# A change to a kernel

A Trainium2 kernel in raw Bass. Each change is traced through the code before it is run; then its result is given, and at the end why.

## The inputs

From the reference program:

~~~python
D_MODEL = 1024
BATCH = 1
SEQ = 256
DEPTH = 2
D_MIX = D_MODEL
N_GROUPS = 4
GROUP_WIDTH = D_MIX // N_GROUPS
HEAD_DIM = 64
N_HEADS_GROUP = GROUP_WIDTH // HEAD_DIM
CONF_KERNEL = 31
SHORT_KERNEL = 3
FFN_KERNEL = 3
D_FF = 2816
BLOCK_Q = 128
RET_CHUNK = 128
ROPE_BASE = 10000.0
NORM_EPS = 1e-6
N_IN_SLICES = 12
D_IN = N_IN_SLICES * GROUP_WIDTH
DEPTH_2 = 1
GRID_W = 64
CTX_LEN = 256
NH_M = 4
DQK_M = D_MODEL // 8
DV_M = D_MODEL // 4
MLSTM_CHUNK = 128
NH_D = 8
DH_D = D_MODEL // 16
Q_BLOCK = 128
N_EXPERTS = 32
TOP_K = 4
D_FF_2 = D_MODEL
SWIGLU_LIMIT = 7.0
SWIGLU_ALPHA = 1.702
EXPERT_BLOCK = 128
SPLIT_SIZES = (NH_M * DQK_M, NH_M * DQK_M, NH_M * DV_M, 4 * NH_M, NH_M * DV_M,
               NH_D * 2 * DH_D, NH_D * 2 * DH_D, NH_D * 2 * DH_D, D_MODEL, D_MODEL)
IN_COLS = sum(SPLIT_SIZES)
_drawn_inputs = setup_inputs
def setup_inputs(seed=0):
    out = dict(first_inputs(seed))
    for name, value in second_inputs(seed + 1).items():
        if name != "x":
            out[name + "_2"] = value
    return out
def setup_inputs(seed=0):
    import zlib
    import numpy as np
    out = dict(_drawn_inputs(seed))
    spreads = {}
    factors = {'conf_ln_b': 4.476,
     'ctx_2': 2.887,
     'ada_b_2': 4.112,
     'norm1_g_2': 8.0,
     'norm2_g_2': 6.953,
     'mlstm_gate_b_2': 2.72,
     'mlstm_norm_g_2': 8.0,
     'diff_lambda_2': 8.0,
     'diff_norm_g_2': 8.0,
     'router_b_2': 8.0,
     'exp_b1_2': 28.921,
     'exp_b2_2': 64.0,
     'final_norm_g_2': 8.979}
    for name, (base, spread) in spreads.items():
        noise = np.random.default_rng([zlib.crc32(name.encode()), seed]).standard_normal(out[name].shape)
        drawn = base * np.exp(spread * noise) if base else spread * noise
        out[name] = jnp.asarray(drawn.astype(out[name].dtype))
    for name, factor in factors.items():
        out[name] = (out[name] * factor).astype(out[name].dtype)
    return out
~~~

## The kernel

This version passes the check below. Parts that the changes do not touch are left out, as marked.

~~~python
from contextlib import ExitStack
import numpy as np
import concourse.bass as bass
from concourse import mybir
F32 = mybir.dt.float32
F32R = mybir.dt.float32r
ALU = mybir.AluOpType
ACT = mybir.ActivationFunctionType
AX = mybir.AxisListType.X
P = 128
T = 256
TT = T // P
D = 1024
KC = D // P
# ... lines 15 to 19 left out
SC_K = 3
# ... lines 21 to 23 left out
EPS = 1e-6
SCALE = HD ** -0.5
WORK = 21600
XHAT_AT = 2526
# ... lines 28 to 34 stand in the diff
DIAG = 384
COL_MIX_PRE = 0
COL_CONF_W = COL_MIX_PRE + KC
COL_CONF_B = COL_CONF_W + 2 * CONF_K
COL_CONF_LG = COL_CONF_B + 2
COL_CONF_LB = COL_CONF_LG + 2
COL_SC_W = COL_CONF_LB + 2
COL_FFN_PRE = COL_SC_W + 2 * SC_K
COL_FFN_W = COL_FFN_PRE + KC
# ... lines 44 to 115 left out
S = ST * P
NHD, DHD = 8, 64
N_EXP, TOP_K = 32, 4
# ... lines 119 to 131 left out
def shape_constants2():
# ... lines 133 to 143 left out
    first = (d % (2 * nf)) < nf
# ... lines 145 to 177 left out
def cond_column(chunk):
    part_, k = divmod(chunk, KC)
# ... lines 180 to 236 left out
    if key in MOE_WHERE:
        b, n = MOE_WHERE[key]
        return b, l * MOE_FILLS[b] + (DEPTH * LAYER_FILLS[b] + B2_FILLS[b] + n)
    if key in B2_WHERE:
# ... lines 241 to 244 left out
def build_program(nc, w, out):
    with ExitStack() as ctx:
        def sb(name, n, p=P):
            return ctx.enter_context(nc.sbuf_tensor(name, [p, n], F32))
        def sem(name):
            return ctx.enter_context(nc.semaphore(name))
        psum = ctx.enter_context(nc.psum_tensor("psum", [P, 8, 512], F32))
# ... lines 252 to 288 left out
        xhat = part(TT * D, TT, D)
# ... lines 290 to 392 left out
        b1_rows, b1_split = (f(CAT_AT + 2048, 2 * D) for f in (at, split_at))
        b1_high = split_at(CAT_AT, 2 * D)
        b2_rows = g_rows[:, 0, :]
# ... lines 396 to 399 left out
        xgT = at(mid, KC * P, KC, P)
        pick = at(mid + 1024, TT * P, TT, P)
# ... lines 402 to 433 left out
        modT = tiny(64, 32, 2)
        scale1, shift1 = tiny(16, 2, KC), tiny(16, 2, KC)
        scale2 = tiny(KC)
# ... lines 437 to 454 left out
        filled = [sem(f"bank{b}_filled") for b in range(8)]
        evacuated = [sem(f"bank{b}_evacuated") for b in range(8)]
        half_loaded = [sem(f"half_slot{s}_loaded") for s in range(RING)]
        expert_loaded = [sem(f"expert_slot{s}_loaded") for s in range(PAIR_RING)]
        hT_high_ready, w_high_ready, w_split, unit_used, product_ready, ff_high_ready, c_loaded = (
            sem(n) for n in ("hT_high_ready", "weights_high_ready", "weights_split", "unit_used", "ff_product_ready",
                             "ff_high_ready", "c_loaded"))
        slot_free = sem("slot_free")
        const_loaded, mix_cols_loaded, mix_rows_loaded, ffn_par_loaded = (
            sem(n) for n in ("const_loaded", "mix_columns_loaded", "mix_rows_loaded", "ffn_par_loaded"))
        x_tile_loaded = [sem(f"x_tile{t}_loaded") for t in range(TT)]
        zeros_ready, tables_loaded = sem("zeros_ready"), sem("tables_loaded")
        x_ready, half_squared, ctx_rms_ready = sem("x_ready"), sem("half_row_squared"), sem("ctx_rms_ready")
        act_step, dve_step = sem("act_step"), sem("dve_step")
        rms_ready, xhat_tile_ready, xhat_ready = (sem(n) for n in ("rms_ready", "xhat_tile_ready", "xhat_ready"))
        x_tile_ready, head_rms_ready = sem("x_tile_ready"), sem("head_rms_ready")
        sb_abs, sb_log, sb_soft, sb_attn = (
            sem(n) for n in ("sb_abs_ready", "sb_log_ready", "sb_soft_ready", "sb_attn_ready"))
        rq_ready, rk_ready, ret_var_ready, ret_std_ready, ret_ready = (
            sem(n) for n in ("rq_ready", "rk_ready", "ret_var_ready", "ret_std_ready", "ret_ready"))
        conf_ready, conf_sq_ready, conf_normed, conf_cat = (
            sem(n) for n in ("conf_conv_ready", "conf_sq_ready", "conf_normed", "conf_cat_ready"))
        sc_cat = sem("sc_cat_ready")
        tap_ready, silu_ready, ff_ready = (sem(n) for n in ("first_tap_ready", "silu_ready", "ff_ready"))
        out_stored = sem("out_stored")
# ... lines 480 to 483 left out
        (early_loaded, ctx_loaded, g_bias_loaded, norm_row_loaded, late_loaded, siluc_ready, scale1_ready, ctx_hat_ready,
         gate_abs_ready, gate_log_ready, gate_ready, cummax_ready, m_neg_ready, decay_exp_ready,
         h_ready, h_normed, lam_sum_ready, lam_exp_ready, qk_ready, row_max_ready, probs_ready,
         attn_ready, b_normed, y_ready) = (sem(n) for n in names)
        pairs_step, mask_ready, exp_ready, gates_ready, passes_ready = (
            sem(n) for n in ("pairs_step", "chosen_ready", "exp_ready", "expert_gates_ready", "passes_ready"))
        picks_ready, sig_ready, hidden_ready, combined, out_ready = (
            sem(n) for n in ("picks_ready", "glu_sigmoid_ready", "hidden_ready", "pair_combined", "out_ready"))
        expert_slot_free, b1_loaded, b2_loaded = sem("expert_slot_free"), sem("b1_rows_loaded"), sem("b2_rows_loaded")
        out_high_ready, out_split_ready = sem("w_out_high_ready"), sem("w_out_split_ready")
        cat_high_ready, cat_split_ready = sem("cat_high_ready"), sem("cat_split_ready")
        third_part_loaded = sem("third_slot_part_loaded")
        b1_high_ready, b1_split_ready = sem("b1_high_ready"), sem("b1_split_ready")
        L2 = DEPTH
        x_half_ready, router_ready = sem("x_half_ready"), sem("router_ready")
        b2_scaled, first_pick_ready = sem("b2_scaled"), sem("first_pick_ready")
        last_half_loaded, last_rows_loaded = [sem(f"last_slot{n}_half_loaded") for n in (2, 3, 4)], [sem(f"last_slot5_row{k}_loaded") for k in range(3)]
# ... lines 501 to 506 stand in the diff
        ab_high_ready, y_high_ready, y_split_ready = sem("ab_high_ready"), sem("y_high_ready"), sem("y_split_ready")
        ctx_high_ready, ctx_u_ready, mod2_ready = (sem(n) for n in ("ctx_high_ready", "ctx_u_ready", "second_modulation_ready"))
        cond_loaded, cond_done = [sem(f"cond_chunk{b}_loaded") for b in (0, 1)], sem("cond_chunk_done")
# ... lines 510 to 513 left out
        def bank_of(key):
            return earlier_fills(key, 0)[0]
        def fill(pe, key, l):
            b, n = earlier_fills(key, l)
            pe.wait_ge(evacuated[b], n + 1)
            return psum[:, b, :]
        def take(eng, key, l):
            b, n = earlier_fills(key, l)
            eng.wait_ge(filled[b], n + 1)
            return psum[:, b, :]
        def after_evacuation(eng, key, l):
            b, n = earlier_fills(key, l)
            eng.wait_ge(evacuated[b], n + 2)
# ... lines 527 to 535 left out
        def after_unit(eng, n, l):
# ... lines 537 to 539 left out
            else:
                eng.wait_ge(unit_used, l * UNITS_INSIDE + sum(item_of_layer_unit(i) is None for i in range(n + 1)))
        def unit_weights(n, v):
# ... lines 543 to 546 left out
            if v is not None:
# ... lines 548 to 558 left out
        def after_unit2(eng, n):
# ... lines 560 to 562 left out
            else:
                eng.wait_ge(unit_used, DEPTH * UNITS_INSIDE + sum(item_of_unit(i) is None for i in range(n + 1)))
# ... lines 565 to 632 left out
        def expert_slot(pe, it, odd, n, wait=True):
# ... lines 634 to 663 left out
        def load_mixer_columns(eng, l):
            eng.dma_start(cols[:, 0:COL_FFN_PRE], w["cols"][l][:, 0:COL_FFN_PRE]).then_inc(mix_cols_loaded, 16)
# ... lines 666 to 668 left out
        def load_ffn_parameters(eng, l):
            eng.dma_start(cols[:, COL_FFN_PRE:N_COLS], w["cols"][l][:, COL_FFN_PRE:N_COLS]).then_inc(ffn_par_loaded, 16)
            eng.dma_start(ffn_row, w["norm_ffn_post"][l:l + 1, :].partition_broadcast(P)).then_inc(ffn_par_loaded, 16)
# ... lines 672 to 675 left out
        def _(sp):
            def load_slot(l, n):
# ... lines 678 to 690 left out
                for h in (0, 1):
# ... lines 692 to 697 left out
                    elif l:
# ... lines 699 to 701 left out
            def load_cond():
                i = n_cond[0]
                n_cond[0] += 1
                to, loaded, _ = cond_place(i)
                if i:
                    sp.wait_ge(cond_done, i if i <= 16 else i - 1)
                sp.dma_start(to, w["ada_wT_2"][COND_CHUNKS[i]]).then_inc(loaded, 16)
# ... lines 709 to 734 left out
            def pair(it, j, odd, part=None):
                for n, (kind, q) in enumerate(PAIR_SLOTS):
                    src = w["exp_w1_2" if kind == "w1" else "exp_w2_2"][j, q]
                    to = expert_place(n, odd)
                    loaded = expert_loaded[place_of(n, odd)]
                    if part == "first" and n == 2:
                        sp.wait_ge(w_split, DEPTH * len(UNITS) + len(B2_UNITS) - 4)
                        sp.dma_start(to[:, 0:2 * HALF], src[:, 0:2 * HALF]).then_inc(third_part_loaded, 16)
                        sp.wait_ge(w_split, DEPTH * len(UNITS) + len(B2_UNITS))
                        sp.dma_start(to[:, 2 * HALF:], src[:, 2 * HALF:]).then_inc(loaded, 16)
                        continue
                    elif part == "first" and n == 4:
                        sp.wait_ge(x_summed, 1)
                        sp.wait_ge(xhat_ready, 2 * L2 + 2)
                        sp.dma_start(early_rows[1][:, :], w["exp_w2_2"][0, 1, :, 3 * D:5 * D]).then_inc(early_rows_loaded[1], 16)
                        rows = lambda k: slice(2 * D * k, 2 * D * (k + 1))
                        for k in range(3):
                            sp.wait_ge(first_rows_free, k + 1)
                            sp.dma_start(to[:, rows(k)], src[:, rows(k)]).then_inc(first_rows_loaded, 16)
                        sp.wait_ge(expert_slot_free, 6 * it + (n + 1))
                        sp.dma_start(to[:, rows(3)], src[:, rows(3)]).then_inc(loaded, 16)
                        continue
                    elif part == "first" and n == 5:
                        sp.wait_ge(first_rows_free, 4)
                        sp.dma_start(to[:, 0:3 * D], src[:, 5 * D:]).then_inc(loaded, 16)
                        continue
                    elif part == "second" and n in (0, 1, 2, 4):
                        sp.wait_ge(first_halves_free, min(n, 3) + 1)
                        sp.dma_start(to[:, 0:2 * HALF], src[:, 0:2 * HALF]).then_inc(second_halves_loaded[n], 16)
                        sp.wait_ge(expert_slot_free, 6 * it + (n + 1))
                        sp.dma_start(to[:, 2 * HALF:], src[:, 2 * HALF:]).then_inc(loaded, 16)
                        continue
                    elif part == "second" and n == 3:
                        sp.dma_start(to[:, 3 * D:], src[:, 3 * D:]).then_inc(second_tail_loaded, 16)
                        take(sp, ("OUT", 1), 0)
                        sp.dma_start(to[:, 0:3 * D], src[:, 0:3 * D]).then_inc(loaded, 16)
                        continue
                    else:
                        sp.wait_ge(expert_slot_free, 6 * it + (n + 1))
                    if part == "last" and n in (2, 3, 4):
                        sp.dma_start(to[:, 0:2 * HALF], src[:, 0:2 * HALF]).then_inc(last_half_loaded[n - 2], 16)
                        sp.dma_start(to[:, 2 * HALF:], src[:, 2 * HALF:]).then_inc(loaded, 16)
                    elif part == "last" and n == 5:
                        for k in range(4):
                            rows = slice(2 * D * k, 2 * D * (k + 1))
                            sp.dma_start(to[:, rows], src[:, rows]).then_inc(last_rows_loaded[k] if k < 3 else loaded, 16)
                    else:
                        sp.dma_start(to, src).then_inc(loaded, 16)
# ... lines 783 to 785 left out
            for i in range(4):
# ... lines 787 to 789 left out
                sp.dma_start(out[t * P:(t + 1) * P, cut], xhat[:, t, cut]).then_inc(out_stored, 16)
            sp.wait_ge(out_stored, 64)
        @block.gpsimd
        def _(pool):
# ... lines 794 to 800 left out
            for dst, src in ((flatten(gate_w), w["gate_w_2"]),
# ... lines 802 to 806 left out
                pool.dma_start(dst, src).then_inc(early_loaded, 16)
            for i, c0 in enumerate((2 * D, 5 * D)):
# ... lines 809 to 811 left out
            pool.wait_ge(h_normed, 1)
            pool.dma_start(norm_row, w["diff_norm_g_2"].rearrange("l a b -> l (a b)").partition_broadcast(P)
                           ).then_inc(norm_row_loaded, 16)
            after_evacuation(pool, ("O", NHD - 1), L2)
            for dst, src in ((router_w, w["router_w_2"][0].rearrange("(k p) e -> p k e", p=P)),
                             (final_row, w["final_norm_g_2"].partition_broadcast(P))):
                pool.dma_start(dst, src).then_inc(late_loaded, 16)
            pool.wait_ge(x_tile_ready, 1)
            pool.wait_ge(x_ready, 1)
            for part_ in (0, 1):
                pool.dma_start(b1_rows[N_EXP * part_:N_EXP * (part_ + 1), :], w["exp_b1_2"][0]).then_inc(b1_loaded, 16)
            pool.dma_start(b2_rows[0:N_EXP, :], w["exp_b2_2"][0]).then_inc(b2_loaded, 16)
        @block.scalar
        def _(act):
            n_step, n_squared = [0], [0]
            def step(ins, l):
                n_step[0] += 1
                ins.then_inc(act_step, 1)
                act.wait_ge(act_step, n_step[0])
            def flat(v):
                return v.rearrange("p a b -> p (a b)")
            def rms_of(rows, l, before, squares_out=xhat):
# ... lines 834 to 851 left out
            def square_of_bank(key, l, t, half):
                half_square(take(act, (key, 2 * t + half), l), t, half, l)
            def square_of_sum(key, l, t, half):
                after_evacuation(act, (key, 2 * t + half), l)
                half_square(x[:, t, 512 * half:512 * half + 512], t, half, l)
            def root(t):
                nc.scalar.activation(rms[:, t:t + 1], half_sumsq[:, 2 * t + 1:2 * t + 2], ACT.Sqrt, bias=half_mean[:, t:t + 1],
# ... lines 859 to 866 stand in the diff
                        ins = nc.scalar.activation(hT_split[:, 0, k, t * P:(t + 1) * P], b[:, c * P:(c + 1) * P], ACT.Copy, scale=cols[:, col + k:col + k + 1])
                    ins.then_inc(hT_high_ready, 1)
            def layer_splits(l):
                def split(n):
                    if n >= UNIT_BUFFERS:
                        after_unit(act, n - UNIT_BUFFERS, l)
                    elif l:
# ... lines 874 to 886 left out
            def layer(l):
# ... lines 888 to 894 left out
                high_rows("T", l, 0, COL_MIX_PRE)
# ... lines 896 to 950 left out
                if l == 0:
                    act.wait_ge(c_loaded, 16)
                    nc.scalar.activation(cond_work[:, 0:2 * D], cond_work[:, 0:2 * D], ACT.Silu).then_inc(siluc_ready, 1)
# ... lines 954 to 968 stand in the diff
                    b = take(act, ("U", 2 * g + u), l)
                    for c in (0, 1):
                        at = COL_FFN_W + (2 * FFC) * 2 + u * FFC + 2 * g + c
# ... lines 972 to 1014 left out
                square_of_bank("D", l, 0, 0)
                square_of_bank("D", l, 0, 1)
                root(0)
                square_of_bank("D", l, 1, 0)
                square_of_sum("D", l, 0, 0)
                square_of_bank("D", l, 1, 1)
# ... lines 1021 to 1026 left out
            def second():
# ... lines 1028 to 1154 left out
                for i in range(4):
                    half, t = divmod(i, 2)
                    act.wait_ge((x_tile_ready, x_ready)[t] if half else x_half_ready, 1 if half else t + 1)
# ... lines 1158 to 1164 left out
                                             scale=1.0 / D)
                evac(("R", 3), l, flat(xT[:, 6:8, :]), take(act, ("R", 3), l))
                evac(("LP", 0), l, logit_parts, take(act, ("LP", 0), l)[:, 0:T])
                act.wait_ge(mask_ready, 1)
# ... lines 1169 to 1182 stand in the diff
                        nc.scalar.activation(b1_high[N_EXP:2 * N_EXP, :], b1_rows[N_EXP:2 * N_EXP, :], ACT.Copy).then_inc(b1_high_ready, 1)
                        nc.scalar.activation(b1_split[0:N_EXP, :], b1_rows[0:N_EXP, :], ACT.Copy).then_inc(b1_split_ready, 1)
                    for n in (0, 1):
                        after_evacuation(act, ("GLU", n), it)
                        nc.scalar.activation(sig[n], glu[n], ACT.Sigmoid, scale=ALPHA).then_inc(sig_ready, 1)
                        if n == 0:
                            b = take(act, ("ST", 0), it)
                            if part == "first":
                                nc.scalar.activation(gT[0:N_EXP, :], b[0:N_EXP, T:2 * T], ACT.Copy)
                            evac(("ST", 0), it, spread_T, b[:, 0:T])
                            evac(("AT2", 0), it, flat(actT[:, 0:4, :]), take(act, ("AT2", 0), it))
                    if part != "last":
                        gathered(it + 1)
                n = over_pairs(act, pair, begin)
                load_root_table()
                for t in range(TT):
                    for half in (0, 1):
                        act.wait_ge(combined, 3 * PAIRS * n + (2 if t else half))
                        i = 2 * t + half
                        step(nc.scalar.activation(xhat[:, t, 512 * half:512 * half + 512], psum[:, i, :], ACT.Square,
# ... lines 1203 to 1214 left out
        def _(dve):
# ... lines 1216 to 1224 left out
            def normalise_tile(n, t):
                inverse_rms(n, t)
                nc.vector.tensor_scalar(xhat[:, t, :], x[:, t, :], rinv[:, t:t + 1], None, ALU.mult
                                        ).then_inc(xhat_ready if t else xhat_tile_ready, 1)
            def times_gain(key, gain, t, squared):
                for half in (0, 1):
                    cut = slice(512 * half, 512 * half + 512)
                    dve.wait_ge(half_squared, squared[half])
                    step(nc.vector.tensor_tensor(xhat[:, t, cut], psum[:, bank_of((key, 2 * t + half)), :], gain[:, cut], ALU.mult),
                         0, wait=False)
            def add_to_x(l, n, key, t):
                inverse_rms(n, t)
                for half in (0, 1):
                    cut = slice(512 * half, 512 * half + 512)
# ... lines 1239 to 1246 stand in the diff
                    for c in (0, 1):
                        k = 2 * i + c
                        ins = nc.vector.scalar_tensor_tensor(out=hT_split[:, 1, k, tile], in0=b[:, c * P:(c + 1) * P],
                                                             scalar=cols[:, col + k:col + k + 1],
                                                             in1=hT_split[:, 0, k, tile], op0=ALU.mult, op1=ALU.subtract)
                    ins.then_inc(evacuated[bank_of((key, 4 * t + i))], 1)
            def rotate(key, l, dst, ready):
# ... lines 1254 to 1262 left out
                nc.vector.tensor_tensor(d, d, swapped, ALU.add).then_inc(ready, 1)
# ... lines 1264 to 1269 left out
            def conditioning(i, v):
# ... lines 1271 to 1275 left out
                ins = nc.vector.scalar_tensor_tensor(out=cond_junk if v else chunk, in0=chunk, scalar=1.0, in1=silu_rows[v],
                                                     op0=ALU.mult, op1=ALU.mult, accum_out=modT[:, k, g + v:g + v + 1])
                if v == 0:
                    ins.then_inc(cond_done, 1)
            def split2(n):
# ... lines 1281 to 1283 left out
                for i, unit in enumerate(COND_UNITS[:16]):
# ... lines 1285 to 1289 left out
            def first_modulation():
                dve.wait_ge(early_loaded, 112)
                dve.wait_ge(cond_done, 16)
                m = modT[:, 0:2 * KC, :]
                step(nc.vector.tensor_tensor(m, m, ada_b[:, 0:2 * KC, :], ALU.add), L2)
                step(nc.vector.tensor_copy(late_bias, ada_b[:, 2 * KC:4 * KC, 0]), L2, wait=False)
                step(nc.vector.tensor_copy(late_gain, norm_g[:, 1, :]), L2, wait=False)
                for v in (0, 1):
                    step(nc.vector.tensor_copy(shift1[:, v, :], modT[:, 0:KC, v]), L2, wait=False)
                    nc.vector.scalar_tensor_tensor(out=scale1[:, v, :], in0=modT[:, KC:2 * KC, v], scalar=1.0,
                                                   in1=norm_g[:, 0, :], op0=ALU.add, op1=ALU.mult).then_inc(scale1_ready, 1)
            def layer(l):
# ... lines 1302 to 1316 left out
                def conf_taps(lo, hi):
                    for k in range(lo, hi):
                        for c in (0, 1):
                            wk = cols[:, COL_CONF_W + 2 * k + c:COL_CONF_W + 2 * k + c + 1]
                            src = conf_pad[:, c, k:k + T]
# ... lines 1322 to 1352 left out
                nc.vector.scalar_tensor_tensor(out=soft, in0=z, scalar=0.0, in1=soft,
                                               op0=ALU.max, op1=ALU.add).then_inc(dve_step, 1)
# ... lines 1355 to 1364 left out
                step(nc.vector.tensor_tensor(z, z, sb_neg4, ALU.add), l, wait=False)
# ... lines 1366 to 1378 left out
                for k in range(SC_K):
                    for c in (0, 1):
                        wk = cols[:, COL_SC_W + 2 * k + c:COL_SC_W + 2 * k + c + 1]
                        src = sc_pad[:, c, k:k + T]
                        if k == 0:
                            step(nc.vector.tensor_scalar(sc_c[:, c, :], src, wk, None, ALU.mult), l, wait=False)
                        else:
                            dve.wait_ge(dve_step, n_step[0] - 1)
                            step(nc.vector.scalar_tensor_tensor(out=sc_c[:, c, :], in0=src, scalar=wk,
                                                                in1=sc_c[:, c, :], op0=ALU.mult, op1=ALU.add),
# ... lines 1389 to 1392 left out
                for c in (0, 1):
                    ins = nc.vector.scalar_tensor_tensor(out=conf[:, c, :], in0=b[:, 0:T], scalar=-1.0 / GW,
                                                         in1=conf[:, c, :], op0=ALU.mult, op1=ALU.add)
# ... lines 1396 to 1400 left out
                step(nc.vector.tensor_reduce(ret_mu, b, AX, ALU.add), l)
# ... lines 1402 to 1406 left out
                nc.vector.tensor_reduce(ret_var, sqg, AX, ALU.add).then_inc(ret_var_ready, 1)
# ... lines 1408 to 1427 left out
                                        ).then_inc(cat_split_ready, 1)
                out_low(1)
                dve.wait_ge(cat_high_ready, 2 * l + 2)
                nc.vector.tensor_tensor(cat_split[:, 1, 2:4, :].rearrange("p k t -> p (k t)"), take(dve, ("RT", 0), l),
# ... lines 1432 to 1445 stand in the diff
                    for k in (1, 2):
                        for c in (0, 1):
                            at = COL_FFN_W + (2 * FFC) * (2 - k) + u * FFC + 2 * g + c
                            o = taps[:, g % 2, 2 * u + c, k:T]
                            ins = nc.vector.scalar_tensor_tensor(
                                out=o, in0=b[:, c * T:(c + 1) * T - k], scalar=cols[:, at:at + 1], in1=o,
                                op0=ALU.mult, op1=ALU.add)
# ... lines 1453 to 1464 left out
                def conditioning_step(q, i):
# ... lines 1466 to 1473 left out
                    elif i == 2 and q < 15:
# ... lines 1475 to 1486 left out
                if l == DEPTH - 1:
                    b = take(dve, ("CT", 3), L2)
                    for c in (0, 1):
                        ins = nc.vector.tensor_scalar(ctx_u_rows[:, 3, c * T:(c + 1) * T], b[:, c * T:(c + 1) * T],
                                                      scale1[:, 1, 6 + c:7 + c], shift1[:, 1, 6 + c:7 + c], ALU.mult, ALU.add)
# ... lines 1492 to 1503 left out
            def second():
# ... lines 1505 to 1531 left out
                nc.vector.tensor_reduce(lam_sum, lam_prod, AX, ALU.add).then_inc(lam_sum_ready, 1)
# ... lines 1533 to 1554 left out
                nc.vector.tensor_tensor(g_sub.rearrange("p s (d h) -> p (s d) h", d=2), in_gate, f_sum, ALU.subtract
                                        ).then_inc(evacuated[bank_of(("F", 9))], 1)
# ... lines 1557 to 1565 left out
                for i in range(8):
                    for d in (0, 1):
                        src, dst = cummax[d][i % 2], cummax[d][(i + 1) % 2]
# ... lines 1569 to 1611 left out
                def outputs(h):
                    for i in range(4):
                        take(dve, ("H", 4 * h + i), l)
                    first = bank_of(("H", 4 * h))
# ... lines 1616 to 1680 left out
                def rope(h):
# ... lines 1682 to 1691 left out
                    step(nc.vector.tensor_tensor(d_q[:, h % 4, :], r[:, 0:T], turned[:, 0:T], ALU.add), l, wait=False)
                    nc.vector.tensor_tensor(d_kT[:, h % 4, T:S], r[:, T:S], turned[:, T:S], ALU.add).then_inc(qk_ready, 1)
# ... lines 1694 to 1700 left out
                def difference(h):
                    for t in range(TT):
# ... lines 1703 to 1709 left out
                        nc.vector.scalar_tensor_tensor(out=p0, in0=p0, scalar=row_inv[:, t, 0:1], in1=p1,
                                                       op0=ALU.mult, op1=ALU.add).then_inc(attn_ready, 1)
# ... lines 1712 to 1739 left out
                nc.vector.tensor_tensor(m, m, late_bias, ALU.add).then_inc(mod2_ready, 1)
# ... lines 1741 to 1761 left out
                for g in (0, 1):
# ... lines 1763 to 1770 left out
                    for i in (0, 1):
# ... lines 1772 to 1781 left out
                        nc.vector.tensor_tensor(y[i], y[i], gate_bb[:, cut], ALU.add).then_inc(y_ready, 1)
# ... lines 1783 to 1794 left out
                step(nc.vector.memset(logits[:, :, N_EXP:], below), l, wait=False)
                split_until(ITEM_UNIT["wo", 0] + 2)
                for i in range(4):
# ... lines 1798 to 1803 left out
                    nc.vector.tensor_tensor(x[:, t, cut], x[:, t, cut], gated[i], ALU.add
                                            ).then_inc((x_ready if t else x_tile_ready) if half else x_half_ready, 1)
# ... lines 1806 to 1815 left out
                for t in range(TT):
                    ins = nc.vector.scalar_tensor_tensor(out=logits[:, t, 0:N_EXP], in0=b[:, t * N_EXP:(t + 1) * N_EXP],
                                                         scalar=rinv[:, t:t + 1], in1=logit_bias,
                                                         op0=ALU.mult, op1=ALU.add)
                ins.then_inc(evacuated[bank_of(("L", 0))], 1)
                after_evacuation(dve, ("L", 0), l)
                for t in range(TT):
                    step(nc.vector.max(top8[:, t, :], logits[:, t, 0:N_EXP]), l, wait=t == 1)
# ... lines 1824 to 1827 left out
                nc.vector.tensor_tensor(chosen, logits[:, :, 0:N_EXP], others[:, :, 0:N_EXP], ALU.not_equal
# ... lines 1829 to 1832 left out
                for t in range(TT):
                    ins = nc.vector.scalar_tensor_tensor(out=by_pair(pair_slot)[:, t], in0=pairs(b[:, t * N_EXP:(t + 1) * N_EXP]),
                                                         scalar=1.0, in1=pairs(chosen[:, t, :]), op0=ALU.add, op1=ALU.mult)
# ... lines 1836 to 1839 left out
                step(nc.vector.tensor_scalar(pair_slot, pair_slot, -1.0, None, ALU.add), l)
                def expert_gates():
                    dve.wait_ge(exp_ready, 1)
                    step(nc.vector.tensor_tensor(gate_row, exps[:, :, 0:N_EXP], chosen, ALU.mult), l)
                    step(nc.vector.tensor_reduce(gate_sum, gate_row, AX, ALU.add), l)
                    step(nc.vector.reciprocal(gate_inv, gate_sum), l)
                    nc.vector.tensor_tensor(gate_row, gate_row, gate_inv.unsqueeze(2).broadcast_to([P, TT, N_EXP]), ALU.mult
# ... lines 1847 to 1850 left out
                def count_passes():
                    after_evacuation(dve, ("CN", 0), l)
                    step(nc.vector.tensor_scalar(n_pass, most, float(CAP), 1.0, ALU.is_gt, ALU.add), l)
                    for k in range(2, T // CAP):
                        step(nc.vector.scalar_tensor_tensor(out=n_pass, in0=most, scalar=float(k * CAP), in1=n_pass,
                                                            op0=ALU.is_gt, op1=ALU.add), l)
# ... lines 1857 to 1859 left out
                def chosen_rows(four):
                    return nc.vector.tensor_tensor(to_slots(pick), slots4, four.unsqueeze(2).broadcast_to([P, 4, CAP]), ALU.is_equal)
                def gathered(it):
                    b = take(dve, ("G", 1), it)
                    for k in range(4):
                        ins = nc.vector.tensor_scalar(xgT[:, 4 + k, :], b[:, k * P:(k + 1) * P], scale2[:, 4 + k:5 + k],
                                                      modT[:, 2 * KC + 4 + k, 0:1], ALU.mult, ALU.add)
                    ins.then_inc(evacuated[bank_of(("G", 1))], 1)
                def begin(it, j, part=None):
                    chosen_rows(pair_slot[:, 4 * j:4 * j + 4]).then_inc(first_pick_ready, 1)
                    dve.wait_ge(first_pick_ready, 1 if part == "first" else 2)
                    if part == "first":
# ... lines 1872 to 1877 stand in the diff
                    def pair_step(ins):
                        n_pair_step[0] += 1
                        ins.then_inc(pairs_step, 1)
                        dve.wait_ge(pairs_step, 5 * it + n_pair_step[0])
                    four = pair_slot[:, bass.ds(4 * j, 4)]
                    nc.vector.tensor_copy(pick_e.rearrange("p (x s) -> p x s", x=2),
                                          cst2("pick")[:, bass.ds(2 * j, 2)].unsqueeze(2).broadcast_to([P, 2, CAP]))
                    pair_step(nc.vector.tensor_scalar(four, four, -float(CAP), None, ALU.add))
                    nc.vector.tensor_tensor(to_slots(pick_gated), to_slots(pick),
# ... lines 1887 to 1894 left out
                    if part == "first":
                        count_passes()
                        dve.wait_ge(b2_loaded, 16)
                        nc.vector.tensor_tensor(b2_rows[0:N_EXP, :], b2_rows[0:N_EXP, :], g_rows[0:N_EXP, 1, :], ALU.mult
                                                ).then_inc(b2_scaled, 1)
                        low_ = slice(N_EXP, 2 * N_EXP)
                        dve.wait_ge(b1_high_ready, 1)
                        nc.vector.tensor_tensor(b1_split[low_, :], b1_rows[low_, :], b1_high[low_, :], ALU.subtract
                                                ).then_inc(b1_split_ready, 1)
                    for n in (0, 1):
# ... lines 1905 to 1909 left out
                        pair_step(nc.vector.scalar_tensor_tensor(out=lin[n], in0=lin[n], scalar=1.0, in1=glu[n],
                                                                 op0=ALU.add, op1=ALU.mult))
# ... lines 1912 to 1915 left out
                    if part not in ("first", "last"):
                        gathered(it + 1)
# ... lines 1918 to 1921 left out
                    if part == "first":
                        gathered(it + 1)
                    dve.sem_inc(pairs_step, 1)
                n = over_pairs(dve, pair, begin)
                for t in range(TT):
                    dve.wait_ge(combined, 3 * PAIRS * n + 1 + t)
                    inverse_rms(8 * L2 + t + 5, t)
                    for half in (0, 1):
                        cut = slice(512 * half, 512 * half + 512)
                        nc.vector.scalar_tensor_tensor(out=xhat[:, t, cut], in0=psum[:, 2 * t + half, :],
# ... lines 1932 to 1938 left out
        def _(pe):
            def mm(out_, lhsT, rhs, first=True, last=True):
                return nc.tensor.matmul(out_, lhsT, rhs, start=first, stop=last)
            def done(ins, key):
                ins.then_inc(filled[bank_of(key)], 1)
# ... lines 1944 to 1947 left out
            def transposed(key0, l, n, rows=xhat, wait=True):
# ... lines 1949 to 1993 left out
            def second():
# ... lines 1995 to 2069 left out
                def token_rows(key, s, tiles, second=None, within_first=None):
                    skip_slot(key, s)
                    for j in range(4):
# ... lines 2073 to 2075 left out
                        order = list(enumerate(tiles))
                        if j == 0 and within_first:
                            order = order[2:] + order[:2]
# ... lines 2079 to 2227 left out
                for g in (0, 1):
                    for key in ("pa", "pb", "wa", "wb"):
# ... lines 2230 to 2235 left out
                        begun = (key, g) == ("pa", 0)
# ... lines 2237 to 2242 left out
                        if (g, key) in ((1, "pb"), (1, "wb")):
                            take(pe, (key, 3), l)
                            pe.sem_inc(expert_slot_free, 1)
                pe.wait_ge(late_loaded, 32)
                pe.wait_ge(mod2_ready, 1)
                def rows_turned(half):
                    for t in range(TT):
                        pe.wait_ge((x_ready if t else x_tile_ready) if half else x_half_ready, 1 if half else t + 1)
# ... lines 2251 to 2261 left out
                for s_ in (0, 1):
                    skip_slot("wo", s_)
                    for j in range(4):
# ... lines 2265 to 2267 left out
                        for t in range(TT):
                            item = ("wo", 2 * s_ + t)
                            b = fill(pe, item, l) if j == 0 else psum[:, bank_of(item), :]
                            for k in (0, 1):
                                for q, (a, v) in enumerate(PASSES):
# ... lines 2273 to 2281 left out
                pe.sem_inc(expert_slot_free, 2)
                rows_turned(1)
                def sum_up(i, lhsT, rhs, first=False):
                    return nc.tensor.matmul(psum[:, i, :], lhsT, rhs, start=first, stop=True, skip_group_check=True)
# ... lines 2286 to 2303 left out
                for t in range(TT):
                    ins = mm(b[:, t * N_EXP:(t + 1) * N_EXP], logit_parts[:, t * P:(t + 1) * P], cst2("pick"))
# ... lines 2306 to 2311 left out
                mm(b[:, 0:N_EXP], before, chosen[:, 0, :])
                mm(b[:, N_EXP:2 * N_EXP], ones, chosen[:, 0, :], True, False)
                done(mm(b[:, N_EXP:2 * N_EXP], before, chosen[:, 1, :], False, True), ("PC", 0))
                b = fill(pe, ("CN", 0), l)
                mm(b[:, 0:N_EXP], ones, chosen[:, 0, :], True, False)
                done(mm(b[:, 0:N_EXP], ones, chosen[:, 1, :], False, True), ("CN", 0))
                def add_biases(sums):
                    pe.wait_ge(b2_scaled, 1)
                    for i in sums:
                        t, n = divmod(i, 2)
                        sum_up(i, gT[0:N_EXP, t * P:(t + 1) * P], b2_rows[0:N_EXP, 512 * n:512 * n + 512])
# ... lines 2323 to 2339 stand in the diff
                        b = fill(pe, ("AT2", n), it)
                        for c in range(4):
                            ins = nc.tensor.transpose(b[:, c * P:(c + 1) * P], act_[n][:, c * P:(c + 1) * P], ident)
                        done(ins, ("AT2", n))
# ... lines 2344 to 2350 stand in the diff
                        if q == 1:
                            after_evacuation(pe, ("G", 1), it)
                        in_halves = part == "last" and q >= 2
                        if in_halves:
                            pe.wait_ge(last_half_loaded[q - 2], 16)
                        if part == "second":
                            pe.wait_ge(second_halves_loaded[q] if q < 3 else second_tail_loaded, 16)
                        wt = expert_slot(pe, it, odd, q, not in_halves)
                        if part == "first" and q == 2:
                            pe.wait_ge(third_part_loaded, 16)
# ... lines 2361 to 2366 stand in the diff
                                for xx in (0, 1):
                                    ins = part_mm(psum[:, bank_of(key), :], xx, xgT[:, 4 * kh + k, :],
                                                  wt[xx](k, 512 * i, 512 * i + 512), kh + k == 0)
                                    if xx and (k, i) == (3, 1):
                                        ins.then_inc(expert_slot_free, 1)
                                    elif part == "first" and xx and i and (q, k) in ((0, 0), (0, 1), (0, 2), (1, 1)):
                                        ins.then_inc(first_rows_free, 1)
                                    elif xx and i and (part, q, k) in (("first", 2, 1), ("first", 3, 1), ("second", 0, 1)):
                                        ins.then_inc(first_halves_free, 1)
                        if kh == 1:
                            if n == 0:
                                pe.wait_ge(picks_ready, it + 1)
                                if part == "first":
                                    pe.wait_ge(b1_split_ready, 2)
                            for key, c0 in zip(banks, (512 * n, D + 512 * n)):
                                done(nc.tensor.matmul(psum[:, bank_of(key), :], pick_e[0:2 * N_EXP, :],
                                                      b1_split[0:2 * N_EXP, c0:c0 + 512], start=False, stop=True,
                                                      skip_group_check=True), key)
                        if q == 2:
# ... lines 2386 to 2388 left out
                            if part == "first":
                                pe.wait_ge(gates_ready, 1)
                                for t in range(TT):
                                    ins = nc.tensor.transpose(b[0:N_EXP, T + t * P:T + (t + 1) * P], gate_row[:, t, :], ident)
# ... lines 2393 to 2399 left out
                    for q in (0, 1):
# ... lines 2401 to 2405 left out
                        if part == "first":
# ... lines 2407 to 2411 left out
                        if part == "first" and q:
# ... lines 2413 to 2420 left out
                        order = ([(k, n) for k in range(4) for n in (0, 1)] if q == 0 or by_rows else
                                 [(k, n) for n in (0, 1) for k in range(4)])
                        for k, n in order:
# ... lines 2424 to 2429 left out
                            for xx in (0, 1):
# ... lines 2431 to 2434 left out
                                elif xx and (k, n) == (3, 1):
                                    ins.then_inc(expert_slot_free, 1)
# ... lines 2437 to 2441 left out
                    for t in range(TT):
                        for n in (0, 1):
# ... lines 2444 to 2446 left out
                            ins.then_inc(expert_slot_free if (t, n) == (1, 0) else combined, 1)
# ... lines 2448 to 2625 left out
def pack_cols(inputs):
    def chunks(a):
# ... lines 2628 to 2686 left out
    arrays.update(const=shape_constants(), cols=pack_cols(inputs), const2=shape_constants2(), cols2=pack_cols2(inputs),
                  c_rows=pack_c(inputs), **pack_weights(inputs))
# ... lines 2689 to 2694 left out
~~~

## The check

Each version is built for the chip and then run in the instruction-level simulator with its race detector on. The run must end, and the outputs must be finite and agree with the reference within bounds. A version can fail by a data race, a semaphore race, a deadlock, NaN or inf, wrong values, a read of memory that it has not written, or a refusal by the build. The simulator fills memory that was never written with NaN and refuses most reads of bytes that still belong to an earlier tile. The race detector takes semaphore waits and drains, with what follows from them, as order. Queue order serves between TensorE's matmuls and transposes, except in the row-tile case below; on another engine it does not order a compute instruction's write after an earlier compute instruction's read, whatever the distance. It also counts as data races, when nothing orders them, two engines on one PSUM bank and 32-partition quadrant, reads included; two matmuls from different row tiles of one tiling mode into one bank and quadrant; and two Pool instructions in which different Q7 cores both read or both write the same 16 partitions, the cores being counted from each operand's start partition. A wait on an engine's compute instruction covers its earlier compute instructions. Most reads of SBUF or PSUM bytes last written under another tensor's name are refused, padding included.

## Change 1, to the kernel above

~~~diff
--- before.py
+++ after.py
@@ -28,7 +28,6 @@
 CAT_AT = XHAT_AT + 2 * 2048
 HALF = 2048
 TILE_ORDER = ((0, 0), (1, 0), (0, 1), (1, 1), (2, 0), (2, 1), (3, 0), (3, 1))
-TILE_BY_TILE = tuple((i, t) for t in range(TT) for i in range(4))
 ROW_SLICES = (4, 5, 6, 7, 8)
 RING = 5
 UNIT = 1024
@@ -501,6 +500,7 @@
         u_high_ready, u_ready = sem("u_high_ready"), sem("u_ready")
         first_rows_free, first_rows_loaded = sem("first_slots_rows_free"), sem("first_slots_rows_loaded")
         x_summed = sem("x_summed")
+        first_chunk_evacuated, later_chunks_evacuated = sem("first_pair_chunk0_evacuated"), sem("first_pair_chunks23_evacuated")
         early_rows_loaded = [sem(f"early_rows{i}_loaded") for i in (0, 1)]
         second_tail_loaded = sem("second_pair_fourth_slot_tail_loaded")
         first_halves_free, second_halves_loaded = sem("halves_free"), [sem(f"second_pair_slot{n}_half_loaded") for n in range(5)]
@@ -859,8 +859,8 @@
                                      scale=1.0 / D).then_inc(rms_ready, 1)
             def evac(key, l, out_, in_, func=ACT.Copy, **kw):
                 nc.scalar.activation(out_, in_, func, **kw).then_inc(evacuated[bank_of(key)], 1)
-            def high_rows(key, l, n, col, order=TILE_ORDER):
-                for i, t in order:
+            def high_rows(key, l, n, col):
+                for i, t in TILE_ORDER:
                     b = take(act, (key, 4 * t + i), l)
                     for c in (0, 1):
                         k = 2 * i + c
@@ -954,15 +954,13 @@
                 nc.scalar.activation(flat(cat_split[:, 0, 2:4, :]), take(act, ("RT", 0), l), ACT.Copy).then_inc(cat_high_ready, 1)
                 split_until(MIX_UNITS + 1)
                 load_root_table()
-                act.wait_ge(ffn_par_loaded, 32 * l + 32)
                 for t in range(TT):
                     for square in (square_of_bank, square_of_sum):
                         square("M", l, t, 0)
                         square("M", l, t, 1)
                         root(t)
-                        if t and square is square_of_bank:
-                            high_rows("F", l, 4, COL_FFN_PRE, TILE_BY_TILE[0:2])
-                high_rows("F", l, 4, COL_FFN_PRE, TILE_BY_TILE[2:])
+                act.wait_ge(ffn_par_loaded, 32 * l + 32)
+                high_rows("F", l, 4, COL_FFN_PRE)
                 def first_tap(g, u):
                     if g >= 2 and u == 0:
                         act.wait_ge(ff_ready, l * 11 + (g - 1))
@@ -1169,14 +1167,16 @@
                 for t in range(TT):
                     ins = nc.scalar.activation(exps[:, t, 0:N_EXP], logits[:, t, 0:N_EXP], ACT.Exp, bias=neg_top[:, t:t + 1])
                 ins.then_inc(exp_ready, 1)
-                def gathered(it):
+                def gathered(it, part=None):
                     b = take(act, ("G", 0), it)
-                    for k in range(4):
+                    for k in range(2 if part == "first" else 4):
                         ins = nc.scalar.activation(xgT[:, k, :], b[:, k * P:(k + 1) * P], ACT.Identity,
                                                    scale=scale2[:, k:k + 1], bias=modT[:, 2 * KC + k, 0:1])
+                        if part == "first" and k == 0:
+                            ins.then_inc(first_chunk_evacuated, 1)
                     ins.then_inc(evacuated[bank_of(("G", 0))], 1)
                 def begin(it, j, part=None):
-                    gathered(it)
+                    gathered(it, part)
                 def pair(it, j, odd, part=None):
                     if part == "first":
                         act.wait_ge(b1_loaded, 32)
@@ -1239,8 +1239,8 @@
                     nc.vector.scalar_tensor_tensor(out=x[:, t, cut], in0=xhat[:, t, cut], scalar=rinv[:, t:t + 1],
                                                    in1=x[:, t, cut], op0=ALU.mult, op1=ALU.add
                                                    ).then_inc(evacuated[bank_of((key, 2 * t + half))], 1)
-            def low_rows(key, l, n, col, order=TILE_ORDER, begun=0):
-                for j, (i, t) in enumerate(order, begun):
+            def low_rows(key, l, n, col):
+                for j, (i, t) in enumerate(TILE_ORDER):
                     dve.wait_ge(hT_high_ready, 16 * l + (2 * n + j + 1))
                     b = psum[:, bank_of((key, 4 * t + i)), :]
                     tile = slice(t * P, (t + 1) * P)
@@ -1432,14 +1432,12 @@
                                         cat_split[:, 0, 2:4, :].rearrange("p k t -> p (k t)"), ALU.subtract
                                         ).then_inc(evacuated[bank_of(("RT", 0))], 1)
                 split_until(MIX_UNITS + 1)
-                dve.wait_ge(ffn_par_loaded, 32 * l + 32)
                 for t in range(TT):
                     times_gain("M", mix_row, t, (16 * l + 4 * t + 1, 16 * l + 4 * t + 2))
                     add_to_x(l, 8 * l + 2 * t + 3, "M", t)
-                    if t:
-                        low_rows("F", l, 4, COL_FFN_PRE, TILE_BY_TILE[0:2])
                     normalise_tile(8 * l + 2 * t + 4, t)
-                low_rows("F", l, 4, COL_FFN_PRE, TILE_BY_TILE[2:], 2)
+                dve.wait_ge(ffn_par_loaded, 32 * l + 32)
+                low_rows("F", l, 4, COL_FFN_PRE)
                 def later_taps(g, u):
                     b = take(dve, ("U", 2 * g + u), l)
                     dve.wait_ge(tap_ready, l * 22 + (2 * g + u + 1))
@@ -1872,6 +1870,11 @@
                         expert_gates()
                         b = take(dve, ("CN", 0), l)
                         nc.vector.tensor_reduce(most, b[:, 0:N_EXP], AX, ALU.max).then_inc(evacuated[bank_of(("CN", 0))], 1)
+                        b = take(dve, ("G", 0), it)
+                        for k in (2, 3):
+                            nc.vector.tensor_scalar(xgT[:, k, :], b[:, k * P:(k + 1) * P], scale2[:, k:k + 1],
+                                                    modT[:, 2 * KC + k, 0:1], ALU.mult, ALU.add
+                                                    ).then_inc(later_chunks_evacuated, 1)
                     gathered(it)
                 def pair(it, j, odd, part=None):
                     n_pair_step = [0]
@@ -2323,17 +2326,24 @@
                 def part_mm(b, xx, lhs, rhs, first=False, last=False):
                     rows = slice(CAP * xx, CAP * (xx + 1))
                     return nc.tensor.matmul(b[rows, :], lhs[:, rows], rhs, start=first, stop=last, skip_group_check=True)
+                def gather_bank(it, g, chunks):
+                    b = fill(pe, ("G", g), it)
+                    for c in chunks:
+                        k = 4 * g + c
+                        for t in range(TT):
+                            ins = mm(b[:, c * P:(c + 1) * P], xhat[:, t, k * P:(k + 1) * P], pick[:, t, :], t == 0, t == 1)
+                    if c == 3:
+                        done(ins, ("G", g))
                 def gather(it):
                     for g in (0, 1):
-                        b = fill(pe, ("G", g), it)
-                        for c in range(4):
-                            k = 4 * g + c
-                            for t in range(TT):
-                                ins = mm(b[:, c * P:(c + 1) * P], xhat[:, t, k * P:(k + 1) * P], pick[:, t, :], t == 0, t == 1)
-                        done(ins, ("G", g))
+                        gather_bank(it, g, range(4))
                 def begin(it, j, part=None):
                     pe.wait_ge(first_pick_ready, 1 if part == "first" else 2)
-                    gather(it)
+                    if part == "first":
+                        gather_bank(it, 0, range(4))
+                        gather_bank(it, 1, (0, 1))
+                    else:
+                        gather(it)
                 def pair(it, j, odd, part=None):
                     def hidden_transposed(n):
                         pe.wait_ge(hidden_ready, 2 * it + (n + 1))
@@ -2344,7 +2354,8 @@
                     def gather_next():
                         pe.wait_ge(pairs_step, 5 * it + 2)
                         gather(it + 1)
-                    after_evacuation(pe, ("G", 0), it)
+                    if part != "first":
+                        after_evacuation(pe, ("G", 0), it)
                     for q in range(4):
                         n, kh = divmod(q, 2)
                         banks = [("GLU", n), ("LIN", n)]
@@ -2361,6 +2372,15 @@
                         for k in range(4):
                             if in_halves and k == 2:
                                 expert_slot(pe, it, odd, q)
+                            if part == "first" and q == 0:
+                                if k == 0:
+                                    pe.wait_ge(first_chunk_evacuated, 1)
+                                elif k == 1:
+                                    after_evacuation(pe, ("G", 0), it)
+                                else:
+                                    pe.wait_ge(later_chunks_evacuated, k - 1)
+                                if k == 2:
+                                    gather_bank(it, 1, (2, 3))
                             for i, key in enumerate(banks):
                                 if kh + k == 0:
                                     fill(pe, key, it)
~~~

### Trace

1. Hunks in order.
 - `TILE_BY_TILE` goes away. Two semaphores, `first_chunk_evacuated` and `later_chunks_evacuated`, appear.
 - ACT `high_rows` loses `order` and always walks `TILE_ORDER`.
 - ACT layer: all M squares and roots run first, then the `ffn_par_loaded` wait, then all eight F tiles.
 - ACT `gathered(it, part)`: for the first pair only chunks k = 0, 1 of bank G0 go to `xgT`; `first_chunk_evacuated` rises after k = 0 and `evacuated[G0]` after k = 1.
 - DVE `low_rows` loses `order` and `begun`; the DVE layer runs both tiles' add and normalise, then the eight F tiles.
 - DVE `begin("first")`: new reads of G0 chunks 2, 3 into `xgT[:, 2:4]`, with `later_chunks_evacuated` raised by each.
 - PE: `gather_bank` is split out. The first pair fills G0 whole and half of G1, and the rest of G1 comes inside q = 0, k = 2.
 - PE pair: the leading wait on G0 is skipped for the first pair and replaced by waits per chunk.

2. F rows, counts. `low_rows` waits for `hT_high_ready >= 16*l + 2*4 + j + 1`, so 16l+9 at j = 0, 16l+13 at j = 4 and 16l+16 at j = 7. ACT raises it once per tile: eight for T, then eight for F. Before the change `begun=2` kept the same numbering across the split. Both engines now walk the same `TILE_ORDER`, so the j-th wait covers the tile being read. The counts close.

3. F rows, a cycle? Tile keys 4t+i are evacuated as 0, 1, 4, 5, 2, 3, 6, 7. Suppose F had as few as four banks with key n+4 reusing key n's bank: key 4 needs 0, 5 needs 1, 6 needs 2 and 7 needs 3. Each predecessor stands earlier in the list, and keys 0 to 3 need none. On ACT, `square_of_sum("M", l, 1, ...)` waits for DVE's `add_to_x`, which now comes with no F work before it. `normalise_tile(…, 1)` then waits for a root that ACT issues before any F work. No cycle appears. The PE side of F is left out; its final tile, (3, 1), is last in both orders.

4. F parameters: `cols[:, col + k...]` is read after `ffn_par_loaded >= 32*l + 32` on both engines, since the wait still stands before `high_rows` and `low_rows`. This closes.

5. First pair on PE. `begin` waits `first_pick_ready >= 1`, fills G0 with chunks 0 to 3, and since c ends at 3, `done(ins, ("G", 0))` fires. Then G1 chunks 0, 1 are written, c ends at 1 and nothing is signalled. In q = 0:
 - k = 0 waits `first_chunk_evacuated >= 1`.
 - k = 1 waits for G0's `evacuated` n+2, raised by ACT after chunk 1.
 - k = 2 waits `later_chunks_evacuated >= 1`, then finishes G1 and signals it.
 - k = 3 waits for 2.
 Each `xgT[:, k, :]` read therefore follows its writer.

6. Is there a deadlock at k = 2? DVE must have evacuated chunk 2 before PE goes on. DVE needs `filled` of G0, which was signalled in `begin`; DVE's `gathered(it)` on G1 comes after both chunks. ACT needs only G0. No loop. The second `fill(pe, ("G", 1), it)` repeats a wait that is already met.

7. Does splitting G1 harm accumulation? Each chunk runs start at t = 0 and stop at t = 1 in adjacent instructions. The later start clears the written bits of the bank, not its data, and chunks 0, 1 are already complete. G1 is read only after `filled`. `pick` is later rewritten only beyond the DVE's take of G1, so PE's late reads in G1 precede it.

8. Is G0 reused too early? `evacuated[G0]` now rises when ACT is finished, perhaps before DVE's chunks 2, 3. The next fill of G0 is issued by PE after its own waits for `later_chunks_evacuated` 1 and 2, so for the same G0 key the write follows DVE's reads.

9. Who touches bank G0 between `filled` and those waits? ACT: `b = take(act, ("G", 0), it)`, then two activations reading `b[:, 0:128]` and `b[:, 128:256]` over 128 partitions. DVE: `b = take(dve, ("G", 0), it)`, then two `tensor_scalar` reading `b[:, 256:384]` and `b[:, 384:512]` over the same partitions. The columns differ, but both streams read one 2 KiB bank in all four quadrants. The Trainium skill's PSUM page says ScalarE and VectorE accesses to one bank and quadrant collide even when both are reads at disjoint columns, and the check counts reads too.

10. Does any semaphore order the two streams? Both takes wait for the same `filled[b] >= n + 1`, raised by PE. Before its take DVE runs `expert_gates()`, whose `exp_ready` wait covers ACT only up to the Exp, which ACT issues before `gathered`. It then takes ("CN", 0), filled by PE before `begin`. Neither depends on an ACT read of G0. In the other direction ACT's take waits only for PE. `first_chunk_evacuated` is waited on by PE alone, and `later_chunks_evacuated` by PE alone. PE's waits come after both streams and do not order one against the other. The remaining lines of `expert_gates` (1847 to 1850) are left out; the printed lines show no wait on G0's evacuation.

11. Is the overlap there in the passing version? There ACT read all four chunks of G0 and DVE read only G1 by `take(dve, ("G", 1), it)`, so G0 had one reader. The shared bank is new here. The `xgT` writes are to disjoint chunks and raise nothing themselves.

12. Weighing: the FFN reordering closes by its counts and tile order, and the gather handshakes with PE close without a cycle. The fault is ACT and DVE reading bank G0 in the first pair with only a common predecessor. Nothing printed orders them on any schedule, so a detector based on semaphore order should report it. The data would be right in plain simulation, so values and NaN rank far below. The forecast is a data race in the form of a PSUM bank conflict.

Verdict before the run: it fails with a data race (chance of passing: 4 in 100).

### Result

The version failed with a data race.

~~~text
PsumBankConflict: PSUM bank conflict (core 0): Activation READ(psum) and the earlier DVE READ(psum) both use PSUM bank 4, partitions 0-31, and nothing orders them: the earlier instruction is DVE instruction #1299 and engine Activation is only synchronized with DVE instructions through #1290.
Prior Instruction I-5438 : DVE TensorScalarPtr out=[dt.float32@work_set+4958:[[21600, 128], [1, 128]]] in=[dt.float32@psum_set+2432:[[4096, 128], [1, 128]], dt.float32@small_set+99:[[704, 128], [1, 1]], dt.float32@small_set+38:[[704, 128], [1, 1]]] op0=AluOpType.mult reverse0=False op1=AluOpType.add reverse1=False apply_transpose=False is_tensor_scalar_addr=False is_scalar_tensor_tensor=False is_tensor_tensor_scan=False negate_second_output=False  update:S[first_pair_chunks23_evacuated]++1
Current Instruction I-2669 : ACT Activation wait:S[bank4_filled]>=45 out=[dt.float32@work_set+4574:[[21600, 128], [1, 128]]] in=[dt.float32@psum_set+2048:[[4096, 128], [1, 128]], dt.float32@small_set+32:[[704, 128], [1, 1]], dt.float32@small_set+96:[[704, 128], [1, 1]], 0] func=ActivationFunctionType.Identity  update:S[first_pair_chunk0_evacuated]++1
~~~

## Trying a fix

Steps 9 and 10 found it: I-2669 is ACT's chunk 0 read of bank 4, I-5438 is DVE's chunk 2 read, #1299 against #1290. DVE must wait for both ACT reads; `evacuated` for G0 should then rise last, from DVE, because `fill` trusts it for the whole bank.

~~~diff
--- before.py
+++ after.py
@@ -1173,7 +1173,8 @@
                         ins = nc.scalar.activation(xgT[:, k, :], b[:, k * P:(k + 1) * P], ACT.Identity,
                                                    scale=scale2[:, k:k + 1], bias=modT[:, 2 * KC + k, 0:1])
-                        if part == "first" and k == 0:
+                        if part == "first":
                             ins.then_inc(first_chunk_evacuated, 1)
-                    ins.then_inc(evacuated[bank_of(("G", 0))], 1)
+                    if part != "first":
+                        ins.then_inc(evacuated[bank_of(("G", 0))], 1)
                 def begin(it, j, part=None):
                     gathered(it, part)
@@ -1872,8 +1873,9 @@
                         nc.vector.tensor_reduce(most, b[:, 0:N_EXP], AX, ALU.max).then_inc(evacuated[bank_of(("CN", 0))], 1)
                         b = take(dve, ("G", 0), it)
+                        dve.wait_ge(first_chunk_evacuated, 2)
                         for k in (2, 3):
                             nc.vector.tensor_scalar(xgT[:, k, :], b[:, k * P:(k + 1) * P], scale2[:, k:k + 1],
                                                     modT[:, 2 * KC + k, 0:1], ALU.mult, ALU.add
-                                                    ).then_inc(later_chunks_evacuated, 1)
+                                                    ).then_inc(later_chunks_evacuated if k == 2 else evacuated[bank_of(("G", 0))], 1)
                     gathered(it)
                 def pair(it, j, odd, part=None):
@@ -2377,7 +2379,9 @@
                                     pe.wait_ge(first_chunk_evacuated, 1)
                                 elif k == 1:
+                                    pe.wait_ge(first_chunk_evacuated, 2)
+                                elif k == 2:
+                                    pe.wait_ge(later_chunks_evacuated, 1)
+                                else:
                                     after_evacuation(pe, ("G", 0), it)
-                                else:
-                                    pe.wait_ge(later_chunks_evacuated, k - 1)
                                 if k == 2:
                                     gather_bank(it, 1, (2, 3))
~~~

DVE now reads G0 only after ACT's second read completes, and ACT's reads wait on PE alone, so no cycle forms. `evacuated` still rises once for this fill, after the last reader, so its counts and any refill stay sound. PE still starts on chunk 0 early. The remaining risk is a hidden second fault: memory shared with `xgT`, `xhat` or `pick` in left-out lines, now used later by PE. That risk is moderate to small. Chance of passing: 85 in 100.

The patched version passed the check.

The run confirms that the order from ACT's two reads to DVE's clears the report; it was not run on a chip. It cures the fault and gives up the overlap of the two engines' reads of G0. No run tested the move of `evacuated` to DVE alone. "DVE's chunk 2 read" is false: 2432 − 2048 = 384 = 3 · 128, so the message names chunk 3. Chunk 2 was equally unordered.

## Why change 1 failed

The deciding rule stands in the check and in the Trainium skill's PSUM page: two engines on one bank and quadrant conflict when nothing orders them, even when both read and the columns differ. Before the change ACT alone read G0, in `gathered(it)`, and DVE took G1.

A chip would be exposed as well: the skill page reports `PSUM_COLLISION` and mostly wrong data for colliding ScalarE and VectorE reads that overlap in time (not run for this kernel).

The trace in hindsight. The forecast was right, and for the right cause. Steps 9 and 10 decided it.

Step 3 is false in "0, 1, 4, 5, 2, 3, 6, 7". With key 4t+i, `TILE_ORDER` gives 0, 1, 4, 5, 2, 6, 3, 7. Its conclusion survives, since 2 still precedes 6 and 3 precedes 7, but its four-bank reuse was a supposition over left-out lines.

Step 8 considered only the next G0 fill; whether another key shares bank 4 rests on the left-out bank map. The patched version does not depend on that, since `evacuated` for G0 rises after the last read. Step 10 is false in "PE's waits come after both streams": PE's wait at k = 0 follows only ACT's chunk 0 read, and its wait at k = 1 only ACT's two reads. Its conclusion holds, because no printed wait of ACT or DVE before their reads of G0 depends on these waits of PE. Step 10 also noted unseen lines of `expert_gates`; the message settles that they order nothing here, since it puts DVE's read earlier than ACT's and says that nothing orders the two.

To carry over. When a PSUM evacuation is split between ScalarE and VectorE, check that the shares lie in different banks or quadrants, or that a semaphore orders one engine's reads after the other's. Disjoint columns and a common wait on the matmul are not enough.
